# A change to a kernel

A Trainium2 kernel in raw Bass. Each change is traced through the code before it is run; then its result is given, and at the end why.

## The inputs

From the reference program:

~~~python
D_MODEL = 1024
BATCH = 1
SEQ = 512
DEPTH = 2
DEC_BATCH = 8
DEC_SEQ = 8
PAST_LEN = 1024
PAGE_SIZE = 128
N_A = DEPTH // 2
N_B = DEPTH - N_A
D_RNN = D_MODEL
LRU_BW = 256
LRU_BLOCKS = D_RNN // LRU_BW
CONV_W = 4
LRU_C = 8.0
HEAD_DIM = 64
N_HEADS = D_MODEL // HEAD_DIM
N_KV = max(1, N_HEADS // 8)
GROUP = N_HEADS // N_KV
WINDOW = 128
D_FF = ((8 * D_MODEL // 3 + 127) // 128) * 128
EPS = 1e-6
NEG = -1e30
kernel_name = 'yoco_hawk_swa_sink_alibi_decoder'
_drawn_inputs = setup_inputs
def setup_inputs(seed: int = 0) -> dict:
    key = jax.random.key(seed)
    ks = iter(jax.random.split(key, 40))
    f32 = jnp.float32
    def nrm(shape, scale):
        return jax.random.normal(next(ks), shape, f32) * scale
    win_buf = min(WINDOW, PAST_LEN)
    a0 = jax.random.uniform(next(ks), (N_A, D_RNN), f32, 0.9, 0.999)
    s0 = a0 ** (1.0 / LRU_C)
    lam = jnp.log(s0) - jnp.log1p(-s0)
    return {
        'x_prompt': nrm((BATCH, SEQ, D_MODEL), 1.0),
        'x_sample': nrm((DEC_BATCH, DEC_SEQ, D_MODEL), 1.0),
        'state_rg_h': nrm((N_A, DEC_BATCH, D_RNN), 0.5),
        'state_rg_conv': nrm((N_A, DEC_BATCH, CONV_W - 1, D_RNN), 1.0),
        'cache_k': nrm((DEC_BATCH, win_buf, N_KV, HEAD_DIM), 1.0),
        'cache_v': nrm((DEC_BATCH, win_buf, N_KV, HEAD_DIM), 1.0),
        'ffn1_norm': 1.0 + nrm((DEPTH, D_MODEL), 0.01),
        'ffn1_w_gu': nrm((DEPTH, D_MODEL, 2 * D_FF), D_MODEL ** -0.5),
        'ffn1_w_down': nrm((DEPTH, D_FF, D_MODEL), D_FF ** -0.5),
        'mix_norm': 1.0 + nrm((DEPTH, D_MODEL), 0.01),
        'ffn2_norm': 1.0 + nrm((DEPTH, D_MODEL), 0.01),
        'ffn2_w_gu': nrm((DEPTH, D_MODEL, 2 * D_FF), D_MODEL ** -0.5),
        'ffn2_w_down': nrm((DEPTH, D_FF, D_MODEL), D_FF ** -0.5),
        'rg_w_in': nrm((N_A, D_MODEL, 2 * D_RNN), D_MODEL ** -0.5),
        'rg_conv_w': nrm((N_A, CONV_W, D_RNN), CONV_W ** -0.5),
        'rg_conv_b': nrm((N_A, D_RNN), 0.01),
        'rg_w_a': nrm((N_A, LRU_BLOCKS, LRU_BW, LRU_BW), LRU_BW ** -0.5),
        'rg_b_a': nrm((N_A, D_RNN), 0.01),
        'rg_w_x': nrm((N_A, LRU_BLOCKS, LRU_BW, LRU_BW), LRU_BW ** -0.5),
        'rg_b_x': nrm((N_A, D_RNN), 0.01),
        'rg_lambda': lam,
        'rg_w_out': nrm((N_A, D_RNN, D_MODEL), D_RNN ** -0.5),
        'kv_norm': 1.0 + nrm((D_MODEL,), 0.01),
        'w_kv': nrm((D_MODEL, 2 * N_KV * HEAD_DIM), D_MODEL ** -0.5),
        'attn_w_q': nrm((N_B, D_MODEL, N_HEADS * HEAD_DIM), D_MODEL ** -0.5),
        'attn_sinks': nrm((N_B, N_HEADS), 1.0),
        'attn_w_o': nrm((N_B, N_HEADS * HEAD_DIM, D_MODEL), (N_HEADS * HEAD_DIM) ** -0.5),
        'final_norm': 1.0 + nrm((D_MODEL,), 0.01),
    }
def setup_inputs(seed=0):
    import zlib
    import numpy as np
    out = dict(_drawn_inputs(seed))
    spreads = {}
    factors = {'ffn1_norm': 8.0,
     'mix_norm': 16.37,
     'ffn2_norm': 27.992,
     'rg_b_a': 40.622,
     'rg_b_x': 35.471,
     'kv_norm': 127.086,
     'final_norm': 200.0,
     'rg_conv_b': 4.651,
     'attn_sinks': 64.0}
    for name, (base, spread) in spreads.items():
        noise = np.random.default_rng([zlib.crc32(name.encode()), seed]).standard_normal(out[name].shape)
        drawn = base * np.exp(spread * noise) if base else spread * noise
        out[name] = __import__('jax').numpy.asarray(drawn.astype(out[name].dtype))
    for name, factor in factors.items():
        out[name] = (out[name] * factor).astype(out[name].dtype)
    return out
~~~

## The kernel

This version passes the check below. Parts that the changes do not touch are left out, as marked.

~~~python
from contextlib import ExitStack
import concourse.bass as bass
from concourse import mybir
F32 = mybir.dt.float32
F32R = mybir.dt.float32r
ALU = mybir.AluOpType
ACT = mybir.ActivationFunctionType
AX_X = mybir.AxisListType.X
P = 128
D_MODEL, SEQ, DEC_BATCH, DEC_SEQ = 1024, 512, 8, 8
NS = DEC_BATCH * DEC_SEQ
NT = SEQ + NS
HT = NT // 2
KD = D_MODEL // P
# ... lines 15 to 17 left out
HEAD_DIM, N_HEADS, N_KV = 64, 16, 2
WINDOW = 128
NBLK = SEQ // WINDOW
NKEY = WINDOW + NS
# ... lines 22 to 24 left out
NE = PRE + SEQ + DEC_BATCH * SEG
NP = NE - PRE
S0 = SEQ + PRE
NSTATE = 1 + PRE + DEC_BATCH * (1 + PRE)
# ... lines 29 to 77 left out
def build(nc, A):
# ... lines 79 to 90 left out
    with ExitStack() as ctx:
# ... lines 92 to 97 left out
        SHARED = (("xs_hi", XW), ("xs_lo", XW), ("act_hi", KD * NT), ("act_lo", KD * NT), ("gw", 2 * 7 * BW))
# ... lines 99 to 101 left out
        xs_hi, xs_lo, act_hi, act_lo, gw = (sb(name, [P, n], F32R) for name, n in SHARED)
# ... lines 103 to 120 left out
        ps = ctx.enter_context(nc.psum_tensor("ps", [P, 8, 512], F32))
# ... lines 122 to 157 left out
        st_in = take(KD * DEC_BATCH * (1 + PRE)).rearrange("p (m s) -> p m s", m=KD)
# ... lines 159 to 164 left out
        kdup = take(N_KV * NT).rearrange("p (g n) -> p g n", g=N_KV)
        v_tok = take((NBLK + 1) * P).rearrange("p (b n) -> p b n", b=NBLK + 1)
# ... lines 167 to 174 left out
        kc = take(DEC_BATCH * WINDOW).rearrange("p (b n) -> p b n", b=DEC_BATCH)
        vc = take(DEC_BATCH * P).rearrange("p (b n) -> p b n", b=DEC_BATCH)
        bias_n = take(DEC_BATCH * NS).rearrange("p (b n) -> p b n", b=DEC_BATCH)
        dist = take(2 * WINDOW)
        bias_c = take(WINDOW)
        q_s = take(8 * NS).rearrange("p (b n) -> p b n", b=DEC_BATCH)
        s_s = q_p[:, 0:3, :].rearrange("p m n -> p (m n)").rearrange("p (b n) -> p b n", b=DEC_BATCH)
        ptc = q_p[:, 3:5, :].rearrange("p m n -> p (m n)").rearrange("p (b n) -> p b n", b=DEC_BATCH)
        ptn = q_p[:, 5:7, :].rearrange("p m n -> p (m n)").rearrange("p (b n) -> p b n", b=DEC_BATCH)
# ... lines 184 to 274 left out
        scores_done = sem("scores_done")
        max_made = sem("max_made")
        exp_made = sem("exp_made")
        prob_ready = sem("prob_ready")
        prob_turned = sem("prob_turned")
        pt_ready = sem("pt_ready")
        pv_done = sem("pv_done")
        o_hi_made = sem("o_hi_made")
        att_ready = sem("att_ready")
        y_out = sem("y_out")
        y_out_pool = sem("y_out_pool")
        x_scaled = sem("x_scaled")
        FFN_GAIN = [V_F1A, V_F2A, V_F1B, V_F2B]
        MIX_GAIN = [V_MA, V_KV, V_MB]
        FFN_STAT = [0, 2, None, 5]
        Y_DVE = 5
        Y_STORES = ((0, 2), (2, Y_DVE), (Y_DVE, KD))
        Y_ORDER = (0, 5, 1, 2, 6, 3, 4, 7)
        dve_done = [0]
        for j in range(NJ):
            dve_done.append(dve_done[-1] + (j not in act_jobs))
        def evac(j):
            return dve_done[j + 1]
        def slot_free(pe, j):
            if j < 2:
                return
            if j - 2 in act_jobs:
                pe.wait_ge(act_evac, 4 * (j - 1 - dve_done[j - 1]))
            else:
                pe.wait_ge(dve_evac, dve_done[j - 1])
        def wv(s, r, k):
            return s[:, r, k * P:(k + 1) * P]
        def gv(s, first, n=1, step=1):
            v = s.rearrange("p (b n) -> p b n", n=BW)
            return v[:, first:first + (n - 1) * step + 1:step, :]
        def pair_raw(g, first, n=1, step=1):
            return gv(raw, 5 * (g % 2) + first, n, step)
        R_X1, R_A21, R_A22, R_A11, R_A12 = range(5)
        def std_raw(j):
            at = BW * STD_BLOCK[slot_of[j]]
            return raw[:, at:at + KT[j] * P]
        def xb(s, p, first, n=1):
            at = p * X_BLOCKS + first
            return s[:, at * HT:(at + n) * HT].rearrange("p (b n) -> p b n", b=n)
        def xs_at(s, k):
            return s[:, k * NT:(k + 1) * NT]
        def act_tile(a, k):
            return a[:, k * NT:(k + 1) * NT]
        def conv_at(m):
            return NP * (m % 4)
        def halves(ap, at_, w):
            return ap[:, at_:at_ + w]
        EVEN = ((0, HT), (HT, HT))
        BLOCKS = ((0, 256), (256, 320))
        PADDED = ((0, NP // 2), (NP // 2, NP // 2))
        def bank_a(g):
            return 3 * (g % 2)
        def ps2(slot, n=HT):
            return ps[:, 2 * slot:2 * slot + 2, 0:n]
        def two(ap, n=2):
            return ap.rearrange("p (a n) -> p a n", a=n)
        def seg(ap, first, n):
            return ap[:, S0:S0 + DEC_BATCH * SEG].rearrange(
                "p (b s) -> p b s", b=DEC_BATCH)[:, :, first:first + n]
# ... lines 339 to 345 stand in the diff
        block = ctx.enter_context(nc.Block())
        @block.sync
        def _(sp):
            def load_pair(g):
                f, u = divmod(g, FT)
                gate_row, up_row = (A["w_gu"][2 * FT * f + 2 * u + i] for i in range(2))
                for row, at in ((gate_row, R_A11), (up_row, R_A21)):
                    sp.dma_start(pair_raw(g, at, 2), row.rearrange("p (b n) -> p b n", b=2)).then_inc(
                        pair_landed[g % 2], 16)
            def pair(g, g0, c0):
                if g - g0 >= 2:
                    sp.wait_ge(a22_lo_made, g - 1)
                    sp.wait_ge(x43_lo_made, g - 1)
                elif c0 > 0:
                    a, b = run_of[c0 - 1]
                    last = max(j for j in range(a, b) if slot_of[j] // 2 == g % 2)
                    sp.wait_ge(lo_made, last + 1)
                load_pair(g)
            def std_job(j, parts, g1):
                a, b = run_of[j]
                if j - a >= 4:
                    sp.wait_ge(lo_made, j - 3)
                else:
                    g = g1 - 2 + slot_of[j] // 2
                    sp.wait_ge(a22_lo_made, g + 1)
                    sp.wait_ge(x43_lo_made, g + 1)
                at = 0
                for src in parts:
                    n = src.shape[1]
                    sp.dma_start(std_raw(j)[:, at:at + n], src).then_inc(raw_landed[slot_of[j]], 16)
                    at += n
            def ffn(f):
                for c in range(len(CHUNKS)):
                    g0, g1, c0 = pairs_of(f, c)
                    for g in range(g0, g1):
                        if g > 0:
                            pair(g, g0, c0)
                    for m in range(KD):
                        n = NORD[m]
                        a, b = (A["w_dn"][2 * KD * f + KD * i + n] for i in range(2))
                        parts = ((a[:, 0:8 * P],), (a[:, 8 * P:HF * P], b[:, 0:5 * P]), (b[:, 5 * P:HF * P],))[c]
                        std_job(c0 + m, parts, g1)
            def products(j0, rows):
                for i, row in enumerate(rows):
                    std_job(j0 + i, (row,), None)
            sp.dma_start(x[:, 0, :], A["xT"][0]).then_inc(x_loaded[0], 16)
            load_pair(0)
            for m in range(1, N_PAIR):
                sp.dma_start(x[:, m, :], A["xT"][m]).then_inc(x_loaded[m], 16)
            ffn(0)
            products(base["rec"], [A["w_rec"][i] for i in range(base["wout"] - base["rec"])])
            products(base["wout"], [A["w_out"][n] for n in NORD])
            ffn(1)
            products(base["kv"], [A["w_kv"][i] for i in range(2)])
            ffn(2)
            products(base["q"], [A["w_q"][n] for n in range(KD)])
            products(base["wo"], [A["w_o"][n] for n in NORD])
            ffn(3)
            for half in range(2):
                t = slice(HT * half, HT * (half + 1))
                for first, last in (Y_STORES, [(m, m + 1) for m in Y_ORDER])[half]:
                    if first < Y_DVE:
                        sp.wait_ge(y_out, Y_DVE * half + last)
                    else:
# ... lines 410 to 415 left out
        def _(pe):
# ... lines 417 to 439 left out
            def hid_tile(k):
                return act_tile(act_hi, k), act_tile(act_lo, k)
# ... lines 442 to 515 left out
            def turn_values():
                pe.wait_ge(dve_evac, evac(base["kv"] + 1))
                pe.wait_ge(misc_loaded, 32)
                for b in range(NBLK):
                    nc.tensor.transpose(ps[:, 6, b * P:(b + 1) * P], v_t[:, b * P:(b + 1) * P], ident[:, :])
                nc.tensor.transpose(ps[0:NS, 7, 0:P], v_t[:, SEQ:NT], ident[:, :]).then_inc(v_turned, 1)
# ... lines 522 to 601 left out
            def attention():
                def scores(h):
# ... lines 604 to 611 left out
                    for b in range(NBLK):
# ... lines 613 to 628 left out
                def values(h):
# ... lines 630 to 633 left out
                    if h % 2 == 0 and m >= 2:
                        pe.wait_ge(att_ready, m - 1)
                    for b in range(NBLK):
                        for t in ([0] if b == 0 else [2 * b - 1, 2 * b]):
                            kb = b if t == 2 * b else b - 1
                            ins = nc.tensor.matmul(ps[p:p + 64, 2 + m % 2, b * P:(b + 1) * P],
                                                   v_tok[:, kb, 64 * g:64 * g + 64],
# ... lines 641 to 649 left out
                        inside={0: (5, lambda: stats(4)), KD - 1: (1, lambda: scores(1))}.get(m))
                    if m == 4:
                        scores(0)
                    if m == 6:
                        pe.wait_ge(v_tok_made, 1)
                        turn(0)
                for h in range(N_HEADS + 1):
                    if h + 2 < N_HEADS:
                        scores(h + 2)
                    if 0 < h < N_HEADS:
                        turn(h)
                    if h == N_HEADS - 1:
                        sample_scores(0)
                    if h >= 1:
                        values(h - 1)
                sample_scores(1)
                jo = base["wo"]
                pe.wait_ge(bias_added, 1)
                pe.wait_ge(att_ready, KD)
                pe.wait_ge(lo_made, jo + 1)
                half_job(jo, 0)
                turn_sample(0)
                pe.wait_ge(bias_added, 2)
                pe.wait_ge(lo_made, jo + 2)
                half_job(jo + 1, 0, range(5))
                turn_sample(1)
                sample_values(0)
                sample_values(1)
                half_job(jo + 1, 0, range(5, KD))
                pe.wait_ge(att_ready, KD + 1)
                for m in range(2):
                    half_job(jo + m, 1).then_inc(job_done, 1)
            def sample_scores(s):
                for g in range(N_KV):
                    if s == 0:
                        pe.wait_ge(exp_made, N_HEADS - 1 + g)
                    elif g == 0:
                        pe.wait_ge(pt_ready, N_HEADS)
                    else:
                        pe.wait_ge(att_ready, KD)
                    if s == g == 0:
                        pe.wait_ge(att_loaded, 16 * 5)
                    r = slice(64 * g, 64 * g + 64)
                    for b in range(4 * s, 4 * s + 4):
                        bank, c = (4, 0)[g] + b // 2, (b % 2) * NKEY
                        q = q_s[r, b, :]
                        nc.tensor.matmul(ps[r, bank, c:c + WINDOW], q, kc[r, b, :], start=True, stop=True)
                        ins = nc.tensor.matmul(ps[r, bank, c + WINDOW:c + NKEY], q, kdup[r, g, SEQ:NT],
                                               start=True, stop=True)
                    ins.then_inc(sample_scored, 1)
            def turn_sample(s):
                pe.wait_ge(sample_prob, s + 1)
                for b in range(4 * s, 4 * s + 4):
                    c = (b % 4) * P
                    nc.tensor.transpose(ps[:, 4 + 2 * s, c:c + P], s_s[:, b, 0:WINDOW], ident[:, :])
                    ins = nc.tensor.transpose(ps[0:NS, 5 + 2 * s, c:c + P], s_s[:, b, WINDOW:NKEY], ident[:, :])
                ins.then_inc(sample_turned, 1)
            def half_job(j, c, tiles=range(KD)):
                for k in tiles:
                    hi, lo = hid_tile(k)
                    for n, (a, b) in enumerate(((w_hi, hi), (w_hi, lo), (w_lo, hi))):
                        ins = nc.tensor.matmul(ps[:, 2 * (j % 2) + c, 0:HT], wv(a, j % 2, k), halves(b, HT * c, HT),
                                               start=k == n == 0, stop=k == KD - 1 and n == 2)
                return ins
# ... lines 714 to 727 stand in the diff
            recurrent_out()
            ffn(1, 2)
            key_value()
            ffn(2, None)
            attention()
            out_product(base["wo"], 2)
            ffn(3, 5)
            pe.wait_ge(ss_added, (KD - 1) * 6 - 1)
            for c, (o, width) in enumerate(EVEN):
                nc.tensor.matmul(ps[:, 6 + c, 0:width], ones[:, :], ssum[:, o:o + width], start=True, stop=False)
            pe.wait_ge(sq_made, KD * 6)
            for c, (o, width) in enumerate(EVEN):
                ins = nc.tensor.matmul(ps[:, 6 + c, 0:width], ones[:, :], sq[:, (KD - 1) % 2, o:o + width],
                                       start=False, stop=True)
            ins.then_inc(stat_sum, 1)
        @block.scalar
        def _(act):
            def prep(c):
                act.wait_ge(raw_landed[slot_of[c]], landed_at[c])
                if c >= 2:
                    act.wait_ge(job_done, c - 1)
                nc.scalar.activation(w_hi[:, c % 2, 0:KT[c] * P], std_raw(c), ACT.Copy).then_inc(hi_made, 1)
            def prep_next(j):
                if j + 2 < run_of[j][1]:
                    prep(j + 2)
            def hi_a(g):
                act.wait_ge(pair_landed[g % 2], 32 * (g // 2 + 1))
                if g:
                    act.wait_ge(p2_done, g)
                nc.scalar.activation(gv(g_hi, A11, 2), pair_raw(g, R_A11, 2), ACT.Copy).then_inc(a_hi_made, 1)
            def hi_a22(g):
                if g:
                    act.wait_ge(p4_done, g)
                nc.scalar.activation(gv(g_hi, A22), pair_raw(g, R_A22), ACT.Copy).then_inc(a22_hi_made, 1)
            def hi_x12(g):
                act.wait_ge(x2_made, g + 1)
                if g:
                    act.wait_ge(p6_done, g)
                nc.scalar.activation(gv(g_hi, X1, 2), pair_raw(g, R_X1, 2, 3), ACT.Copy).then_inc(x12_hi_made, 1)
            def hi_x43(g):
                act.wait_ge(x3_made, g + 1)
                if g:
                    act.wait_ge(p7_done, g)
                nc.scalar.activation(gv(g_hi, X4, 2), pair_raw(g, R_A21, 2, 3), ACT.Copy).then_inc(x43_hi_made, 1)
            def snap_v2(g):
                act.wait_ge(p7_done, g + 1)
                if g:
                    act.wait_ge(c22_made, g)
                nc.scalar.activation(s7, ps[:, bank_a(g), 0:HT], ACT.Copy).then_inc(snapv2_made, 1)
            def silu(g):
                act.wait_ge(y_scaled, g + 1)
                nc.scalar.activation(y, y, ACT.Silu).then_inc(silu_made, 1)
            def hid_hi(g, tile, c0):
                act.wait_ge(hid_made, g + 1)
                if tile == 0 and c0 > 0:
                    act.wait_ge(job_done, c0)
                nc.scalar.activation(act_tile(act_hi, tile), y, ACT.Copy).then_inc(hid_hi_made, 1)
            def window(g, g0, g1, c0, stat):
                if g > g0:
                    snap_v2(g - 1)
                hi_x43(g)
                act.wait_ge(p1_done, g + 1)
                if g:
                    act.wait_ge(y_sum_made, g)
                nc.scalar.activation(s1, ps[:, bank_a(g), 0:HT], ACT.Copy).then_inc(snap1_made, 1)
# ... lines 793 to 806 left out
                nc.scalar.activation(s5, ps[:, bank_a(g) + 2, 0:HT], ACT.Copy).then_inc(snap5_made, 1)
                act.wait_ge(p6_done, g + 1)
                nc.scalar.activation(s2, ps[:, bank_a(g), 0:HT], ACT.Copy).then_inc(snapv1_made, 1)
# ... lines 810 to 832 left out
            def x_scaled_to(f, p, t, blocks):
                tile = p if blocks == 0 else p + N_PAIR
                dst = t[:, B11:B12 + 1:B12 - B11, :] if blocks == 0 else t[:, B21:B22 + 1, :]
                nc.scalar.activation(dst, two(x[:, tile, :]), ACT.Copy,
                                     scale=params[:, FFN_GAIN[f], tile:tile + 1]).then_inc(xg_made, 1)
            def x_hi_first(f, i):
                p, t = PORDER[f][i], X_TEMPS[f][i]
                act.wait_ge(xg_made, 2 * (N_PAIR * f + i + 1))
                nc.scalar.activation(xb(xs_hi, p, B11, 3), t[:, B11:B11 + 3, :], ACT.Copy).then_inc(cmb_hi, 1)
            def x_hi_rest(f, i):
                p, t = PORDER[f][i], X_TEMPS[f][i]
                act.wait_ge(cmb_sums, N_PAIR * f + i + 1)
                nc.scalar.activation(xb(xs_hi, p, T1, 4), t[:, T1:T1 + 4, :], ACT.Copy).then_inc(cmb_hi, 1)
            def split_x(s, m, stat, x_job):
                n = NORD[m]
                act.wait_ge(dve_evac, evac(x_job))
                if s is not None:
                    nc.scalar.activation(xs_at(xs_hi, n), x[:, n, :], ACT.Copy,
# ... lines 851 to 888 left out
            def recurrent():
                def round_conv(m):
                    act.wait_ge(xc_made, m + 1)
                    nc.scalar.activation(conv_hi[:, conv_at(m):conv_at(m) + NP], xc[:, m % 4, :],
                                         ACT.Copy).then_inc(xc_hi_made, 1)
                def round_y(m):
                    act.wait_ge(y_made, m + 1)
                    nc.scalar.activation(act_tile(act_hi, m), tmp[m % 2][:, 0:NT], ACT.Copy).then_inc(y_hi_made, 1)
# ... lines 897 to 908 left out
                    if n:
                        act.wait_ge(h_made, 2 * n)
                    for q in range(4):
                        m, (dst, vec) = 2 * n + q // 2, ((rr, V_BA), (ii, V_BX))[q % 2]
                        if q < 3:
                            act.wait_ge(ax_done, 3 * n + q + 1)
                        else:
                            act.wait_ge(job_done, j + 1)
                        nc.scalar.activation(two(dst[:, m % 2, :]), ps2((j % 2, 2, 3, j % 2)[q], NP // 2), ACT.Sigmoid,
                                             bias=params[:, vec, m:m + 1]).then_inc(act_evac, 1)
                    prep_next(j)
                    if n:
                        round_y(2 * n - 2)
                        round_y(2 * n - 1)
                    if ahead:
                        round_conv(2 * n + 3)
                    act.wait_ge(decay_ready, 1)
                    act.wait_ge(act_evac, 4 * n + 4)
                    for m in pair:
                        nc.scalar.activation(tt[:, m % 2, :], rr[:, m % 2, :], ACT.Tanh,
                                             scale=ndecay[:, m:m + 1]).then_inc(tanh_made, 1)
                    act.wait_ge(tanh_made, 2 * n + 2)
                    for m in pair:
                        nc.scalar.activation(rr[:, m % 2, :], rr[:, m % 2, :], ACT.Exp,
                                             scale=decay[:, m:m + 1]).then_inc(a_made, 1)
                    if n:
                        act.wait_ge(y_ready, 2 * n)
                    for m in pair:
                        act.wait_ge(a_made, m + 1)
                        nc.scalar.activation(tmp[m % 2], rr[:, m % 2, :], ACT.Square).then_inc(a2_made, 1)
                    prep_next(base["gate", 2 * n])
                    for m in pair:
                        act.wait_ge(m2_made, m + 1)
                        nc.scalar.activation(tt[:, m % 2, :], tt[:, m % 2, :], ACT.Sqrt).then_inc(mult_made, 1)
                    for m in pair:
                        act.wait_ge(dve_evac, evac(base["gate", m]))
                        nc.scalar.activation(gate[:, m % 2, :], gate[:, m % 2, :],
                                             ACT.Gelu_apprx_tanh).then_inc(gate_out, 1)
                        if m == 2 * n:
                            prep_next(base["gate", m + 1])
                round_y(KD - 2)
                round_y(KD - 1)
            def attention():
                act.wait_ge(misc_loaded, 32)
                for m in range(KD - 1):
                    prep_next(base["q"] + m)
                    if m == 4:
                        exponentials(0)
                for h in range(1, N_HEADS + 1):
                    if h < N_HEADS:
                        exponentials(h)
                    q = h - 1
                    act.wait_ge(prob_turned, q + 1)
                    if q >= 2:
                        act.wait_ge(pv_done, q - 1)
                    nc.scalar.activation(pt[q % 2][:, 0:512], ps[:, 6, :], ACT.Copy)
                    nc.scalar.activation(pt[q % 2][:, 512:7 * P], ps[:, 7, 0:3 * P], ACT.Copy).then_inc(pt_ready, 1)
                    if h == 1:
                        prep_next(base["q"] + KD - 1)
                    if h >= 3 and h % 2 == 1:
                        round_o((h - 3) // 2)
                round_o(KD - 1)
                sample_exponentials(0)
                sample_exponentials(1)
# ... lines 973 to 979 stand in the diff
                two_banks = ps[:, b0:b0 + 2, :].rearrange("p a n -> p (a n)")
                act.wait_ge(max_made, h + 1)
                nc.scalar.activation(sink_exp[:, o:o + 4], neg_max[:, o:o + 4], ACT.Exp, bias=sinks[:, h:h + 1])
                if h >= 2:
                    act.wait_ge(prob_turned, h - 1)
                for b in range(NBLK):
                    t = slice(256 * b + (0 if b else P), 256 * (b + 1))
                    ins = nc.scalar.activation(prob[h % 2][:, t], two_banks[:, t], ACT.Exp,
                                               bias=neg_max[:, o + b:o + b + 1],
                                               accum_out=row_sum[:, o + b:o + b + 1])
                ins.then_inc(exp_made, 1)
            def sample_exponentials(s):
                o = slice(4 * s, 4 * s + 4)
                act.wait_ge(sample_max, s + 1)
                nc.scalar.activation(sink_exp[:, o], neg_max[:, o], ACT.Exp, bias=sinks[:, N_HEADS:N_HEADS + 1])
                for b in range(4 * s, 4 * s + 4):
                    ins = nc.scalar.activation(s_s[:, b, :], s_s[:, b, :], ACT.Exp, bias=neg_max[:, b:b + 1],
                                               accum_out=row_sum[:, b:b + 1])
                ins.then_inc(sample_exp, 1)
            def copy_turned(s):
                act.wait_ge(sample_turned, s + 1)
                b = slice(4 * s, 4 * s + 4)
                nc.scalar.activation(ptc[:, b, :].rearrange("p b n -> p (b n)"), ps[:, 4 + 2 * s, :], ACT.Copy)
                nc.scalar.activation(ptn[0:NS, b, :].rearrange("p b n -> p (b n)"), ps[0:NS, 5 + 2 * s, :],
                                     ACT.Copy).then_inc(sample_pt, 1)
            def round_o(m):
                act.wait_ge(pv_done, 2 * m + 2)
                nc.scalar.activation(act_hi[:, m * NT:m * NT + SEQ], ps[:, 2 + m % 2, :], ACT.Copy).then_inc(o_hi_made, 1)
            def key_value():
                j, f, g = base["kv"], 2, FT * 2
                hi_a(g)
                act.wait_ge(job_done, j)
                for i, p in enumerate(PORDER[f]):
                    for b in range(2):
                        x_scaled_to(f, p, X_TEMPS[f][i], b)
                root(3)
                x_hi_first(f, 0)
                x_hi_rest(f, 0)
                hi_x12(g)
                for i, used in ((1, 4), (2, 7), (3, None)):
                    if used:
                        act.wait_ge(v_tile_used, used)
                    else:
                        act.wait_ge(job_done, j + 2)
                    x_hi_first(f, i)
                    x_hi_rest(f, i)
            act.dma_start(params[:, :, :], A["params"]).then_inc(params_loaded, 16)
            for m in range(N_PAIR, KD):
                act.dma_start(x[:, m, :], A["xT"][m]).then_inc(x_loaded[m], 16)
            act.dma_start(ones[:, :], A["ones"]).then_inc(consts_loaded, 16)
            act.dma_start(eps[:, :], A["eps"]).then_inc(consts_loaded, 16)
            act.wait_ge(params_loaded, 16)
            for i, p in enumerate(PORDER[0]):
                if i == 3:
                    act.wait_ge(cmb_ready, 2)
                for b in range(2):
                    act.wait_ge(x_loaded[p + N_PAIR * b], 16)
                    x_scaled_to(0, p, X_TEMPS[0][i], b)
                x_hi_first(0, i)
                if i == 0:
                    hi_a(0)
                if i == 1:
                    hi_x12(0)
                x_hi_rest(0, i)
# ... lines 1044 to 1058 left out
            for m in range(Y_DVE, KD):
                nc.scalar.activation(x[:, m, :], x[:, m, :], ACT.Copy,
                                     scale=params[:, V_FIN, m:m + 1]).then_inc(x_scaled, 1)
        @block.vector
        def _(dve):
# ... lines 1064 to 1070 left out
            def sub(out, a, b, made):
                nc.vector.tensor_tensor(out, a, b, ALU.subtract).then_inc(made, 1)
# ... lines 1073 to 1123 left out
            def hid_lo(g, tile):
                dve.wait_ge(hid_hi_made, g + 1)
                sub(act_tile(act_lo, tile), y, act_tile(act_hi, tile).bitcast(F32), hid_ready)
# ... lines 1127 to 1179 left out
            def x_sums(f, i):
                t = X_TEMPS[f][i]
                dve.wait_ge(xg_made, 2 * (N_PAIR * f + i + 1))
                own(nc.vector.tensor_tensor(t[:, T1:T3 + 1, :], t[:, B11:B22 + 1:2, :],
                                            t[:, B12:B12 + 1, :].broadcast_to([P, 2, HT]), ALU.subtract))
                own(nc.vector.scalar_tensor_tensor(t[:, T2, :], t[:, B22, :], -1.0, t[:, T1, :],
                                                   ALU.mult, ALU.subtract))
                nc.vector.scalar_tensor_tensor(t[:, T4, :], t[:, T2, :], -1.0, t[:, B21, :],
                                               ALU.mult, ALU.subtract).then_inc(cmb_sums, 1)
# ... lines 1189 to 1195 left out
            def split_x(s, m, stat):
                n = NORD[m]
                if s is not None:
                    dve.wait_ge(xs_hi_made, KD * s + m + 1)
                    nc.vector.scalar_tensor_tensor(xs_at(xs_lo, n), x[:, n, :], params[:, MIX_GAIN[s], n:n + 1],
                                                   xs_at(xs_hi, n).bitcast(F32), ALU.mult,
                                                   ALU.subtract).then_inc(xs_ready, 1)
# ... lines 1203 to 1250 left out
            def recurrent():
                nc.vector.memset(xe[:, :, 0:PRE], 0.0)
                dve.wait_ge(state_loaded, 16)
                def evacuate_x(m, j):
# ... lines 1255 to 1258 left out
                    nc.vector.tensor_copy(seg(xe[:, r, :], 0, PRE),
                                          st_in[:, m, DEC_BATCH:].rearrange("p (b k) -> p b k", b=DEC_BATCH))
# ... lines 1261 to 1263 left out
                    nc.vector.tensor_tensor(seg(xe[:, r, :], PRE, DEC_SEQ),
                                            ps[:, 2 * (j % 2) + 1, 256:256 + NS].rearrange("p (b t) -> p b t", b=DEC_BATCH),
                                            rstd[:, SEQ:NT].rearrange("p (b t) -> p b t", b=DEC_BATCH),
# ... lines 1267 to 1281 left out
                def rest_conv(m):
                    dve.wait_ge(xc_hi_made, m + 1)
                    t = slice(conv_at(m), conv_at(m) + NP)
                    nc.vector.tensor_tensor(conv_lo[:, t], xc[:, m % 4, :], conv_hi[:, t].bitcast(F32),
                                            ALU.subtract).then_inc(xc_ready, 1)
# ... lines 1287 to 1296 left out
                def scan(m):
# ... lines 1298 to 1302 left out
                    before = slice(S0 - 1, S0 - 1 + SEG * (DEC_BATCH - 1) + 1, SEG)
                    nc.vector.memset(rr[:, r, before], 0.0)
                    own(nc.vector.tensor_copy(ii[:, r, before], st_in[:, m, 0:DEC_BATCH]))
# ... lines 1306 to 1309 left out
                def gated(m):
# ... lines 1311 to 1314 left out
                    nc.vector.tensor_tensor(tmp[r][:, SEQ:NT].rearrange("p (b t) -> p b t", b=DEC_BATCH),
                                            hseg(hh[r]),
                                            gate[:, m % 2, SEQ:NT].rearrange("p (b t) -> p b t", b=DEC_BATCH),
                                            ALU.mult).then_inc(y_made, 1)
                def rest_y(m):
                    dve.wait_ge(y_hi_made, m + 1)
                    nc.vector.tensor_tensor(act_tile(act_lo, m), tmp[m % 2][:, 0:NT],
                                            act_tile(act_hi, m).bitcast(F32), ALU.subtract).then_inc(y_ready, 1)
# ... lines 1323 to 1354 left out
            def hseg(v):
                return v[:, S0 - PRE:NP].rearrange("p (b s) -> p b s", b=DEC_BATCH)[:, :, PRE:SEG]
            def key_value():
                j, f, g = base["kv"], 2, FT * 2
                sum_x14(g)
                lo_a(g)
                for i in range(N_PAIR):
                    x_sums(f, i)
                invert(3)
                dve.wait_ge(side_stored, 16 * 3)
                dve.wait_ge(job_done, j + 1)
                for h in range(N_KV):
                    r = slice(64 * h, 64 * h + 64)
                    ins = nc.vector.tensor_tensor(two(kdup[r, h, :]), ps[r, 2 * (j % 2):2 * (j % 2) + 2, 0:HT],
                                                  two(rstd[r, :]), ALU.mult)
                ins.then_inc(dve_evac, 1)
                sum_x23(g)
                x_lo(f, 0)
                lo_x12(g)
                x_lo(f, 1)
                dve.wait_ge(job_done, j + 2)
                nc.vector.tensor_tensor(two(v_t), ps2((j + 1) % 2), two(rstd[:, :]), ALU.mult).then_inc(dve_evac, 1)
                x_lo(f, 2)
                x_lo(f, 3)
            def keep_values():
                dve.wait_ge(v_turned, 1)
                nc.vector.tensor_copy(v_tok[:, 0:NBLK, :].rearrange("p b n -> p (b n)"), ps[:, 6, :])
                nc.vector.tensor_copy(v_tok[0:NS, NBLK, :], ps[0:NS, 7, 0:P]).then_inc(v_tok_made, 1)
            def attention():
                j0 = base["q"]
                scale = HEAD_DIM ** -0.5
                by_seq = lambda v: v.rearrange("p (b t) -> p b t", b=DEC_BATCH)
                dve.wait_ge(att_loaded, 16 * 5)
                dve.wait_ge(misc_loaded, 32)
                for m in range(KD):
                    j = j0 + m
                    g = m // 4
                    dve.wait_ge(job_done, j + 1)
                    nc.vector.scalar_tensor_tensor(q_p[:, m, :].rearrange("p (a n) -> p a n", a=2), ps2(j % 2, 256), scale,
                                                   rstd[:, 0:SEQ].rearrange("p (a n) -> p a n", a=2),
                                                   ALU.mult, ALU.mult)
                    for p in range(2):
                        t = (2 * (m % 4) + p) * DEC_SEQ
                        ins = nc.vector.scalar_tensor_tensor(
                            q_s[64 * g:64 * g + 64, :, t:t + DEC_SEQ],
                            by_seq(ps[64 * p:64 * p + 64, 2 * (j % 2) + 1, 256:256 + NS]), scale,
                            by_seq(rstd[64 * g:64 * g + 64, SEQ:NT]), ALU.mult, ALU.mult)
                    ins.then_inc(dve_evac, 1)
                    if m < KD - 1:
                        prep_next(j)
                    if m == 4:
                        maximum(0)
                    if m == 5:
                        normalise(0)
                    if m == 6:
                        maximum(1)
                normalise(1)
                for h in range(2, N_HEADS + 1):
                    if h < N_HEADS:
                        maximum(h)
                    if h > 2:
                        normalise(h - 1)
                    if h == 5:
                        prep_next(j0 + KD - 1)
                    if h >= 4 and h % 2 == 0:
                        rest_o((h - 4) // 2)
                sample_maximum(0)
                rest_o(KD - 1)
# ... lines 1423 to 1431 stand in the diff
                dve.wait_ge(scores_done, h + 1)
                dve.wait_ge(alibi_made, h + 1)
                for b in range(NBLK):
                    c = 0 if b else P
                    v = two_banks[:, 256 * b + c:256 * (b + 1)]
                    ins = nc.vector.tensor_tensor_reduce(v, v, alibi[:, h % 2, c:], 1.0, sinks[:, h:h + 1], ALU.add,
                                                         ALU.max, neg_max[:, o + b:o + b + 1])
                own(ins)
                nc.vector.tensor_scalar(neg_max[:, o:o + 4], neg_max[:, o:o + 4], -1.0, None,
                                        ALU.mult).then_inc(max_made, 1)
            def normalise(h):
                o = 4 * (h % 2)
                dve.wait_ge(exp_made, h + 1)
                own(nc.vector.tensor_tensor(inv_den[:, o:o + 4], row_sum[:, o:o + 4], sink_exp[:, o:o + 4], ALU.add))
                own(nc.vector.reciprocal(inv_den[:, o:o + 4], inv_den[:, o:o + 4]))
                for b in range(NBLK):
                    t = slice(256 * b + (0 if b else P), 256 * (b + 1))
                    ins = nc.vector.tensor_scalar(prob[h % 2][:, t], prob[h % 2][:, t],
                                                  inv_den[:, o + b:o + b + 1], None, ALU.mult)
                ins.then_inc(prob_ready, 1)
            def sample_maximum(s):
                seqs = slice(4 * s, 4 * s + 4)
                pairs = lambda v: v.rearrange("p (c a) n -> p c a n", a=2)
                for g in range(N_KV):
                    r = slice(64 * g, 64 * g + 64)
                    b0 = (4, 0)[g] + 2 * s
                    dve.wait_ge(sample_scored, 2 * s + g + 1)
                    src = ps[r, b0:b0 + 2, 0:2 * NKEY].rearrange("p c (a n) -> p c a n", a=2)
                    dst = pairs(s_s[r, seqs, :])
                    nc.vector.tensor_tensor(dst[:, :, :, 0:WINDOW], src[:, :, :, 0:WINDOW],
                                            bias_c[r, :].unsqueeze(1).unsqueeze(1).broadcast_to([64, 2, 2, WINDOW]), ALU.add)
                    ins = nc.vector.tensor_tensor(dst[:, :, :, WINDOW:NKEY], src[:, :, :, WINDOW:NKEY],
                                                  pairs(bias_n[r, seqs, :]), ALU.add)
                ins.then_inc(bias_added, 1)
                dve.wait_ge(bias_added, s + 1)
                own(nc.vector.tensor_reduce(neg_max[:, seqs], s_s[:, seqs, :], AX_X, ALU.max))
                nc.vector.tensor_scalar(neg_max[:, seqs], neg_max[:, seqs], sinks[:, N_HEADS:N_HEADS + 1], -1.0,
                                        ALU.max, ALU.mult).then_inc(sample_max, 1)
            def sample_normalise(s):
                seqs = slice(4 * s, 4 * s + 4)
                dve.wait_ge(sample_exp, s + 1)
                own(nc.vector.tensor_tensor(inv_den[:, seqs], row_sum[:, seqs], sink_exp[:, seqs], ALU.add))
                own(nc.vector.reciprocal(inv_den[:, seqs], inv_den[:, seqs]))
                nc.vector.tensor_tensor(s_s[:, seqs, :], s_s[:, seqs, :],
                                        inv_den[:, seqs].unsqueeze(2).broadcast_to([P, 4, NKEY]),
                                        ALU.mult).then_inc(sample_prob, 1)
            def rest_o(m):
                dve.wait_ge(o_hi_made, m + 1)
                t = slice(m * NT, m * NT + SEQ)
                nc.vector.tensor_tensor(act_lo[:, t], ps[:, 2 + m % 2, :], act_hi[:, t].bitcast(F32),
                                        ALU.subtract).then_inc(att_ready, 1)
            for i in range(N_PAIR):
                x_sums(0, i)
                x_lo(0, i)
                if i == 0:
                    sum_x14(0)
                    lo_a(0)
                    sum_x23(0)
                if i == 1:
                    lo_x12(0)
            ffn(0, 0, 0, 1)
            invert(1)
            recurrent()
            mixer_out(base["wout"], 1, 2)
# ... lines 1496 to 1511 left out
        def _(pool):
# ... lines 1513 to 1517 left out
            def save_conv(m):
# ... lines 1519 to 1521 left out
                nc.gpsimd.tensor_copy(
                    st_out[:, m, 1 + PRE + DEC_BATCH:].rearrange("p (b k) -> p b k", b=DEC_BATCH),
                    seg(xe[:, r, :], DEC_SEQ, PRE)).then_inc(conv_saved, 1)
            def save_h(m):
# ... lines 1526 to 1528 left out
                nc.gpsimd.tensor_copy(
                    st_out[:, m, 1 + PRE:1 + PRE + DEC_BATCH],
                    hh[m % 2][:, last:last + SEG * (DEC_BATCH - 1) + 1:SEG]).then_inc(h_saved, 1)
# ... lines 1532 to 1548 left out
            for g in range(N_KV):
# ... lines 1550 to 1553 left out
            for g in range(N_KV):
# ... lines 1555 to 1562 left out
            pool.dma_start(vc, A["cache_v"].rearrange("b s n -> s b n")).then_inc(att_loaded, 16)
# ... lines 1564 to 1577 left out
def kernel(**inputs):
# ... lines 1579 to 1607 left out
    b, tk = np.arange(NS)[None] // DEC_SEQ, np.arange(NS)[None] % DEC_SEQ
    bias_n = np.stack([np.where((b == i) & (tk <= t), -slope * (t - tk), -1e30) for i in range(DEC_BATCH)],
# ... lines 1610 to 1615 left out
    arrays = {
        "xT": np.concatenate([a["x_prompt"][0], a["x_sample"].reshape(NS, D_MODEL)]).T.reshape(KD, P, NT),
# ... lines 1618 to 1630 left out
        "cache_k": a["cache_k"].reshape(DEC_BATCH, WINDOW, P),
        "cache_v": a["cache_v"].reshape(DEC_BATCH, WINDOW, P),
        "k_cT": a["cache_k"].reshape(DEC_BATCH, WINDOW, P).transpose(2, 0, 1),
        "dist": dist, "bias_c": bias_c, "bias_n": bias_n,
    }
    outs = {"yT": (KD, P, NT), "st_out": (P, KD, NSTATE), "k_new": (P, WINDOW + NS), "v_new": (P, WINDOW + NS),
            "ck_out": (DEC_BATCH, WINDOW - DEC_SEQ, P), "cv_out": (DEC_BATCH, WINDOW - DEC_SEQ, P)}
# ... lines 1638 to 1648 left out
    new = {k: r[f"{k}_new"].T.reshape(WINDOW + NS, N_KV, HEAD_DIM) for k in "kv"}
    cache = {k: r[f"c{k}_out"].reshape(DEC_BATCH, WINDOW - DEC_SEQ, N_KV, HEAD_DIM) for k in "kv"}
    rolled = {k: np.concatenate([cache[k], new[k][WINDOW:].reshape(DEC_BATCH, DEC_SEQ, N_KV, HEAD_DIM)], axis=1)
              for k in "kv"}
    c0, c1, c2 = 1, 1 + PRE, 1 + PRE + DEC_BATCH
    out = (y[None, :SEQ], y[SEQ:].reshape(DEC_BATCH, DEC_SEQ, D_MODEL),
           st[None, 0:c0], st[None, None, c0:c1], new["k"][None, :WINDOW], new["v"][None, :WINDOW],
           st[None, c1:c2], st[c2:].reshape(1, DEC_BATCH, PRE, D_MODEL), rolled["k"], rolled["v"])
    return tuple(np.ascontiguousarray(o) for o in out)
~~~

## The check

Each version is built for the chip and then run in the instruction-level simulator with its race detector on. The run must end, and the outputs must be finite and agree with the reference within bounds. A version can fail by a data race, a semaphore race, a deadlock, NaN or inf, wrong values, a read of memory that it has not written, or a refusal by the build. The simulator fills memory that was never written with NaN and refuses most reads of bytes that still belong to an earlier tile.

## Change 1, to the kernel above

~~~diff
--- before.py
+++ after.py
@@ -339,7 +339,12 @@
         def sample_cols(a):
             return a[:, 0:KD * NT].rearrange("p (m n) -> p m n", m=KD)[:, :, SEQ:NT].rearrange(
                 "p m (b t) -> p m b t", b=DEC_BATCH)
-        sample_o = ps[:, 1, :].rearrange("p (b m t) -> p m b t", b=DEC_BATCH, m=KD)
+        sample_o = ps[:, 4:6, :].rearrange("p a n -> p (a n)").rearrange("p (b n) -> p b n", b=DEC_BATCH)
+        def sample_part(g, h2):
+            return sample_o[64 * g:64 * g + 64, :, 64 * g:64 * g + 64].rearrange(
+                "p b (m h t) -> p h m b t", m=4, h=2)[:, h2]
+        def sample_place(a, g, h2):
+            return sample_cols(a)[64 * h2:64 * h2 + 64, 4 * g:4 * g + 4]
         def pairs_of(f, c):
             u0, u1 = CHUNKS[c]
             return FT * f + u0, FT * f + u1, base["dn", f, c]
@@ -714,14 +719,9 @@
             def sample_values(s):
                 pe.wait_ge(sample_pt, s + 1)
                 for b in range(4 * s, 4 * s + 4):
-                    for h2 in range(2):
-                        for g in range(N_KV):
-                            out = ps[64 * h2:64 * h2 + 64, 1, 64 * b + 32 * g:64 * b + 32 * g + 32]
-                            rows = lambda a: a[:, b, 64 * g:64 * g + 64].rearrange(
-                                "p (m h t) -> p h m t", m=4, h=2)[:, h2]
-                            nc.tensor.matmul(out, vc[:, b, 64 * g:64 * g + 64], rows(ptc), start=True, stop=False)
-                            ins = nc.tensor.matmul(out, v_tok[0:NS, NBLK, 64 * g:64 * g + 64], rows(ptn[0:NS]),
-                                                   start=False, stop=True)
+                    nc.tensor.matmul(sample_o[:, b, :], vc[:, b, :], ptc[:, b, :], start=True, stop=False)
+                    ins = nc.tensor.matmul(sample_o[:, b, :], v_tok[0:NS, NBLK, :], ptn[0:NS, b, :],
+                                           start=False, stop=True)
                 ins.then_inc(sample_pv, 1)
             ffn(0, 0)
             recurrent()
@@ -973,7 +973,10 @@
                 copy_turned(0)
                 copy_turned(1)
                 act.wait_ge(sample_pv, 2)
-                nc.scalar.activation(sample_cols(act_hi), sample_o, ACT.Copy).then_inc(o_hi_made, 1)
+                for g in range(N_KV):
+                    for h2 in range(2):
+                        nc.scalar.activation(sample_place(act_hi, g, h2), sample_part(g, h2),
+                                             ACT.Copy).then_inc(o_hi_made, 1)
             def exponentials(h):
                 b0 = 4 if h % 2 == 0 else 0
                 o = 4 * (h % 2)
@@ -1423,9 +1426,12 @@
                 sample_maximum(1)
                 sample_normalise(0)
                 sample_normalise(1)
-                dve.wait_ge(o_hi_made, KD + 1)
-                nc.vector.tensor_tensor(sample_cols(act_lo), sample_o, sample_cols(act_hi).bitcast(F32),
-                                        ALU.subtract).then_inc(att_ready, 1)
+                for g in range(N_KV):
+                    dve.wait_ge(o_hi_made, KD + 2 * g + 2)
+                    for h2 in range(2):
+                        ins = nc.vector.tensor_tensor(sample_place(act_lo, g, h2), sample_part(g, h2),
+                                                      sample_place(act_hi, g, h2).bitcast(F32), ALU.subtract)
+                ins.then_inc(att_ready, 1)
             def maximum(h):
                 o = 4 * (h % 2)
                 two_banks = ps[:, 4 - 4 * (h % 2):6 - 4 * (h % 2), :].rearrange("p a n -> p (a n)")
~~~

### Trace

1. The hunks, in order.
   - Hunk 1: `sample_o` moves from PSUM bank 1 to banks 4 and 5, viewed as [128, 8, 128]. New helpers are `sample_part` (PSUM source) and `sample_place` (columns 512 to 575 of `act_hi` or `act_lo`).
   - Hunk 2: `sample_values` replaces eight matmuls per sequence (four outputs of 64x32) with two into a 128x128 output. Operands are `vc`, `ptc`, `v_tok`, `ptn`; the semaphore is `sample_pv`.
   - Hunk 3: the ScalarE copy becomes four, each raising `o_hi_made`.
   - Hunk 4: the VectorE subtraction becomes four, with a wait per g, and one `att_ready` increment on the last.

2. Shapes of the view. `ps[:, 4:6, :]` flattens to 1024 columns, and 8 sequences give 128 each, so b = 0..3 is bank 4 and b = 4..7 is bank 5. b = 3 ends at column 512 and b = 4 starts the next bank, so no matmul output crosses a bank. `sample_part(g, h2)` takes 64 columns, m=4, h=2, t=8, and yields [64, 4, 8, 8] in order p, m, b, t. `sample_place` slices `sample_cols` ([128, 8, 8, 8]) to [64, 4, 8, 8]. The shapes agree, and the source has three free dims (steps 16, 128, 1), as many as the old view used.

3. Do the values land at the right head? `q_s` stores column `t = (2 * (m % 4) + p) * DEC_SEQ` at partitions 64g. Scores therefore have row 64g + (m, h, t), and after the transposes `ptc[:, b, :]` has that as its column. With stationary `vc[:, b, :]`, output partition is 64g + d. The block with rows 64g and columns 64g is value head g against its own queries; the other two blocks are computed and never read. For g=1, m=2, h2=1: column 64 + 32 + 8 + t goes to partitions 64..127 of tile 4 + 2 = 6. The old code put it at partition 64*h2, column 64b + 32 + 8*2 + t, which its "(b m t)" view read as m=6. The same place results.

4. Are all operand bytes written? `ptc` is three-to-five of `q_p`, 2 x 512 = 1024 = 8 x 128; `copy_turned(s)` writes all 512 columns of four sequences. `ptn[0:NS]` likewise, from four transposes covering columns 0..511 of the odd bank. `v_tok[0:NS, NBLK, :]` is written over all 128 columns by `keep_values`. `vc` is loaded by DMA and `sample_scores(0)` waits `att_loaded` 80. Nothing unwritten is multiplied.

5. Accumulation bits. For each b, the first matmul has start=True and the second, over the same 128 columns, follows at once. The Trainium skill's PSUM page states that a first matmul clears bits across the whole bank but not data. Does b=1's start damage b=0? Its group is already complete, so only bits are lost. No two groups are open together in bank 4 or 5. The half job open around these calls sits in banks 0 to 3.

6. Who else holds banks 4 and 5? `sample_scores(0)`, g=0, writes them; VectorE reads them before `bias_added` 1. `turn_sample(0)` waits `sample_prob` 1, then transposes into 4 and 5. `copy_turned(0)` reads bank 4, then bank 5, and raises `sample_pt` on the second copy; ScalarE is FIFO. `sample_values(0)` waits `sample_pt` 1 and overwrites bank 4 only then. `sample_values(1)` waits 2 and writes bank 5. `turn_sample(1)` and `copy_turned(1)` use banks 6 and 7, so the second copy may run beside `sample_values(0)` without sharing a bank. Ordered throughout.

7. After the writes, ScalarE waits `sample_pv` 2. TensorE meanwhile runs `half_job(jo + 1, 0, range(5, KD))`, in bank 0 or 2, then blocks on `att_ready` KD + 1. That increment is on the last of four VectorE instructions, and each of those follows the ScalarE reads of its part. Later use of banks 4 and 5 by `ffn(3, 5)` comes after that wait on the same queue.

8. Counts. `round_o` raises `o_hi_made` to 8. The four copies take it 9, 10, 11, 12. VectorE waits 8 + 2 = 10 for g=0 and 12 for g=1. `att_ready` is 8 after `rest_o(7)` and 9 after the last subtraction, matching KD + 1. All increments of each come from one engine, and ScalarE never waits on VectorE between its four copies, so no cycle arises.

9. Overlap of the two readers. After 10, VectorE reads banks 4 and 5 at partitions 0..63 while ScalarE may read the same banks at partitions 64..127. Is that a bank conflict? The PSUM page says reads against reads do collide in one bank x 32-partition quadrant, but that accesses to different quadrants of one bank ran clean. Here quadrants 0 and 1 stand against 2 and 3. Within a g both copies have completed before VectorE starts: count 10 covers (0,0) and (0,1), 12 covers (1,0) and (1,1). The quadrant rule separates the engines, unless the detector judges by whole bank, which the printed lines do not settle.

10. SBUF side of that overlap. VectorE at g=0 reads `act_hi` tiles 0..3 and writes `act_lo` tiles 0..3, while ScalarE writes `act_hi` tiles 4..7. The bytes are disjoint. TensorE's `half_job(., 0)` reads columns 0..287 of each tile; the sample columns begin at 512.

11. Operand legality. Start partitions are 0 or 64 with 64 rows. The subtraction has one PSUM input at 64g, one SBUF input at 64*h2 and its output at 64*h2, so it has only one SBUF tensor input and cannot be the two-quadrant SBUF case. The q evacuation uses the same kind of shift on VectorE (`ps` at 64p, output at 64g). For ScalarE with input at 64g and output at 64*h2, the Trainium skill does not say it is forbidden; an operand carries its own start address. Output is 4-byte into SBUF. One instruction spanning two PSUM banks is allowed by the advanced-details page.

12. Weighing. Values, counts, bank reuse and initial contents all close. The riskiest new access is VectorE's g=0 read of banks 4 and 5 beside ScalarE's g=1 read; `dve.wait_ge(o_hi_made, KD + 2 * g + 2)` together with the split at partition 64 keeps them in separate quadrants. The forecast is a pass, with a bank conflict as the remaining possibility.

Verdict before the run: it passes the check (chance of passing: 77 in 100).

### Result

The version passed the check. It also gave the right result on a Trainium2 chip.

## Why change 1 passed

A near version failed with a data race:

~~~text
PsumBankConflict: PSUM bank conflict (core 0): DVE READ(ps) and the earlier Activation READ(ps) both use PSUM bank 4, partitions 0-31, and nothing orders them: the earlier instruction is Activation instruction #1105 and engine DVE is only synchronized with Activation instructions through #1104.
Prior Instruction I-18974 : ACT Activation out=[dt.float32r@act_hi_set+295424:[[4608, 64], [576, 4], [1, 64]]] in=[dt.float32@ps_set+2056:[[4096, 64], [16, 4], [128, 8], [1, 8]], 0, 1, 0] func=ActivationFunctionType.Copy  update:S[o_hi_made]++1
[cut]
~~~

From that version to this one:

~~~diff
--- before.py
+++ after.py
@@ -1428,6 +1428,6 @@
                 sample_normalise(1)
                 for g in range(N_KV):
+                    dve.wait_ge(o_hi_made, KD + 2 * g + 2)
                     for h2 in range(2):
-                        dve.wait_ge(o_hi_made, KD + 2 * g + h2 + 1)
                         ins = nc.vector.tensor_tensor(sample_place(act_lo, g, h2), sample_part(g, h2),
                                                       sample_place(act_hi, g, h2).bitcast(F32), ALU.subtract)
~~~

The place that could most easily break is the overlap of two readers on PSUM banks 4 and 5. ScalarE copies `sample_part(g, h2)` out of those banks while VectorE reads the same parts for the subtraction. For one g, both h2 parts lie on the same 64 partitions and in the same two banks; h2 picks only other columns. So VectorE may start a g only when both ScalarE copies of that g are done. `dve.wait_ge(o_hi_made, KD + 2 * g + 2)` does that: 10 for g=0, 12 for g=1. The copies of g=1 that may still run then use partitions 64 to 127, other quadrants of the banks.

The near version waited inside the h2 loop for `KD + 2 * g + h2 + 1`, which is 9 for the first subtraction. Only the first copy was then sure to have finished. The message names the second: an Activation READ of `ps` starting 8 columns on, the h2=1 part, against the DVE READ in bank 4, partitions 0-31, with DVE synchronized one instruction short.

The rule, reads against reads included, stands in the message and in the Trainium skill's PSUM page: bank by 32-partition quadrant.

The trace in hindsight. The forecast was right. Step 9 decided it: it counted 10 and 12, saw that both copies of a g finish before VectorE starts, and put the remaining overlap in different quadrants. Its open doubt, "unless the detector judges by whole bank", is settled: this version passes, and the message reports bank 4 with partitions 0-31.

Step 7's "in bank 0 or 2" follows from `2 * (j % 2) + c` with c = 0; which of the two it is rests on left-out lines, and the later c = 1 jobs use banks 1 and 3, outside 4 and 5 anyway. The passing run and the chip result also settle step 11's partition shift on ScalarE.

To carry over. When one engine's copy out of PSUM is split into several instructions and a second engine reads the same banks, check that each wait covers every copy on the same bank and 32-partition quadrant that nothing else orders against the read, not only the copy of the same columns.
